# A change to a kernel

A Trainium2 kernel in Tile for eight cores. Each change is traced through the code before it is run; then its result is given, and at the end why.

## The inputs

From the reference program:

~~~python
D_MODEL = 1024
BATCH = 1
SEQ = 2048
DEPTH = 1
CHUNK = 64
WINDOW = 128
WINDOW_CHUNKS = WINDOW // CHUNK
N_Q_HEADS = 8
N_KV_HEADS = 2
Q_PER_KV = N_Q_HEADS // N_KV_HEADS
HEAD_DIM = 64
ATTN_WIDTH = N_Q_HEADS * HEAD_DIM
KV_WIDTH = N_KV_HEADS * HEAD_DIM
SSM_WIDTH = D_MODEL // 2
SSM_GROUP = 16
SSM_GROUPS = SSM_WIDTH // SSM_GROUP
SSM_STATE = 64
DT_MIN = 1e-3
DT_MAX = 1e-1
N_BRANCHES = 2
IN_WIDTH = ATTN_WIDTH + 2 * KV_WIDTH + SSM_WIDTH + N_BRANCHES * D_MODEL
D_FF = 2816
CONV_WIDTH = 3
REL_BUCKETS = 32
REL_MAX_DIST = 128
RMS_EPS = 1e-6
NEG_INF = -1e30
kernel_name = "hybrid_swa_sink_s5_convffn_block"
~~~

The reference program's inputs, by name, type and shape, before any split over the cores:

~~~text
x: bfloat16 [1, 2048, 1024]
w_in: bfloat16 [1, 1024, 3328]
attn_sinks: bfloat16 [1, 8]
w_attn_branch: bfloat16 [1, 512, 1024]
lam_re: bfloat16 [1, 32, 64]
lam_im: bfloat16 [1, 32, 64]
log_dt: bfloat16 [1, 32]
ssm_b_re: bfloat16 [1, 32, 64, 16]
ssm_b_im: bfloat16 [1, 32, 64, 16]
ssm_c_re: bfloat16 [1, 32, 16, 64]
ssm_c_im: bfloat16 [1, 32, 16, 64]
ssm_d: bfloat16 [1, 512]
w_glu: bfloat16 [1, 512, 512]
b_glu: bfloat16 [1, 512]
w_ssm_branch: bfloat16 [1, 512, 1024]
w_out: bfloat16 [1, 1024, 1024]
rel_bias: bfloat16 [32, 8]
norm_mix: bfloat16 [1, 1024]
norm_ffn: bfloat16 [1, 1024]
w_up: bfloat16 [1, 1024, 5632]
conv_w: bfloat16 [1, 3, 5632]
conv_b: bfloat16 [1, 5632]
w_down: bfloat16 [1, 2816, 1024]
norm_final: bfloat16 [1024]
~~~

## The kernel

This version passes the check below. Parts that the changes do not touch are left out, as marked.

~~~python
import math
import ml_dtypes
import numpy as np
import concourse.bass as bass
from concourse import mybir
from concourse import replica_groups as rgp
from concourse.libnrt import CoreAddress
ALL = ("core_a", "core_b", "hbm")
BF = mybir.dt.bfloat16
F32 = mybir.dt.float32
ALU = mybir.AluOpType
ACT = mybir.ActivationFunctionType
AX = mybir.AxisListType
ET = mybir.EngineType
D = 1024
KT = 8
TOK = 256
DFF = 2816
FT = 22
EPS = 1e-6
NEG = -1e30
T = 8
NCH = 256
GROUP = [list(range(8))]
def input_shard_spec():
    return {
        "x": (None, ALL, None),
        "lam_re": (None, ALL, None),
        "lam_im": (None, ALL, None),
        "log_dt": (None, ALL),
        "ssm_b_re": (None, ALL, None, None),
        "ssm_b_im": (None, ALL, None, None),
        "ssm_c_re": (None, ALL, None, None),
        "ssm_c_im": (None, ALL, None, None),
        "ssm_d": (None, ALL),
    }
def _t5_bucket(rel):
    nb, max_exact = 16, 8
    bucket = (rel > 0).astype(np.int32) * nb
    n = np.abs(rel)
    large = max_exact + (
        np.log(np.maximum(n, 1) / max_exact) / np.log(128 / max_exact) * (nb - max_exact)
    ).astype(np.int32)
    large = np.minimum(large, nb - 1)
    return bucket + np.where(n < max_exact, n, large)
def _bc(ap, axis, n):
    a = ap.unsqueeze(axis)
    shape = list(a.shape)
    shape[axis] = n
    return a.broadcast_to(shape)
def kernel(tc, ins, outs):
    nc = tc.nc
    out = outs[0]
    A = {k: ins[k][tuple(slice(None) for _ in ins[k].shape)] for k in ins}
    dve, act, pool_e, pe = nc.vector, nc.scalar, nc.gpsimd, nc.tensor
    bfn = ml_dtypes.bfloat16
    ident_t = nc.inline_tensor(np.eye(128, dtype=np.float32).astype(bfn), name="c_ident")
    ctab = np.zeros((128, NCH + 320), np.float32)
    ctab[:, 0:NCH] = np.arange(NCH)
    rel = np.arange(320) - 191
    ctab[_t5_bucket(rel), NCH + np.arange(320)] = 1.0
    ctab_t = nc.inline_tensor(ctab.astype(bfn), name="c_tab")
    ptab = np.zeros((8, 64, 3), np.float32)
    for r in range(1, 8):
        for p in range(2):
            ptab[r, (r - 1) * 2 + p, p] = 1.0
    ptab[0, :, 2] = NEG
    ptab_t = nc.inline_tensor(ptab.astype(bfn), name="c_ptab")
    bias_dram = nc.dram_tensor("bias_scratch", [64, 8, 320], BF)
    from contextlib import ExitStack
    with ExitStack() as es:
# ... lines 72 to 75 left out
        cur = [mixer.enter_context(tc.sbuf_pool(name="mk", bufs=2))]
        ps = es.enter_context(tc.psum_pool(name="ps", bufs=8))
        es.enter_context(nc.allow_non_contiguous_dma("small parameter loads"))
        def sb(name, shape, dt=F32):
            return cp.tile(shape, dt, name=name)
        def mb(name, shape, dt=F32):
            return mp.tile(shape, dt, name=name)
        def pst(shape, dt=F32, name="pt"):
            return ps.tile(shape, dt, name=name, tag="ps")
        def wk(shape, dt=F32, tag="wk", bufs=2):
            return cur[0].tile(shape, dt, name=tag, tag=tag, bufs=bufs)
        man = es.enter_context(ExitStack())
        man.enter_context(tc.manual_schedule(engines={ET.PE, ET.DVE, ET.Activation, ET.SP, ET.Pool}))
        NP = 9
        x_sb = sb("x_sb", [128, 2, D], BF)
        xv = A["x"][0].rearrange("(t p) d -> p t d", p=128)
        ident = sb("ident", [128, 128], BF)[:]
        iota = mb("iota", [128, NCH], BF)[:]
        onehot = mb("onehot", [32, 320], BF)[:]
        vec_n = mb("vec_n", [8, 128], BF)
        vec_m = mb("vec_m", [12, 128], BF)
        lam_re = mb("lam_re", [128, 2], BF)
        lam_im = mb("lam_im", [128, 2], BF)
        ldt = mb("ldt", [128, 2], BF)
        nc.scalar.dma_start(out=ident, in_=ident_t[:, :])
        nc.sync.dma_start(out=x_sb[:, 0, :], in_=xv[:, 0, :])
        nc.sync.dma_start(out=x_sb[:, 1, :], in_=xv[:, 1, :])
        nc.scalar.dma_start(out=vec_n[:], in_=A["norm_mix"].rearrange("o (k p) -> (o k) p", p=128))
        ldv = A["log_dt"][0:1, :].rearrange("o (a b) -> o b a", b=2)
        for b in range(2):
            nc.gpsimd.dma_start(
                out=ldt[64 * b : 64 * b + 64, :], in_=ldv[:, b, :].broadcast_to([64, 2])
            )
        relb = mb("relb", [32, 8], BF)
        nc.gpsimd.dma_start(out=relb[:], in_=A["rel_bias"][:, :])
        nc.gpsimd.dma_start(out=onehot, in_=ctab_t[0:32, NCH:])
        nc.gpsimd.dma_start(out=iota, in_=ctab_t[:, 0:NCH])
        mhalf = sb("mhalf", [128, 1])
        pool_e.memset(mhalf[:], -0.5)
        zz = mb("zz", [128, 512], BF)
        dve.memset(zz[:], 0.0)
        ones = sb("ones", [128, 128])
        dve.memset(ones[:], 1.0)
        pidv = dve.partition_id()
        prev = dve.snap((pidv + 7) % 8)
        warm = sb("warm", [128, 1])
        act.activation(warm[:], ones[:, 0:1], ACT.Exp)
        ss = mb("ss", [128, 4])
        dve.memset(ss[:], 0.0)
        gx = mb("gx", [128, 2, 2, T, 64], BF)
        dve.memset(gx[:], 0.0)
        ca = mb("ca", [128, 2, 2, NP, 64], BF)
        dve.memset(ca[:], 0.0)
        lall = mb("lall", [128, 8, 64], BF)
        dve.memset(lall[0:64, 0, :], 0.0)
        hst = mb("hst", [128, 2, 2, NCH + 1], BF)
        dve.memset(hst[:, :, :, 0:1], 0.0)
        qpi = mb("qpi", [128, 1])
        dve.memset(qpi[:], math.pi / 2)
        bias = mb("bias", [128, 2, 8, 128], BF)
        def wchunk(view, pool=None, **kw):
            w = (pool or wp).tile([128, 2048], BF, name="w", **(kw or dict(tag="w")))
            k = view.shape[1]
            nc.sync.dma_start(out=w[:].rearrange("p (k n) -> p k n", k=k), in_=view)
            return w[:].rearrange("p (k n) -> p k n", k=k)
        win_v = A["w_in"][0].rearrange("(k p) n -> p k n", p=128)
        def win_chunk(c):
            return wchunk(win_v[:, :, c * 256 : (c + 1) * 256])
        br = mb("br", [128, 2, 16], BF)
        bi = mb("bi", [128, 2, 16], BF)
        w_kv = win_chunk(2)
        w_u = [win_chunk(3), win_chunk(4)]
        nc.sync.dma_start(out=lam_re[:], in_=A["lam_re"][0].rearrange("(a b) p -> (b p) a", b=2))
        nc.sync.dma_start(out=lam_im[:], in_=A["lam_im"][0].rearrange("(a b) p -> (b p) a", b=2))
        nc.sync.dma_start(out=br[:], in_=A["ssm_b_re"][0].rearrange("(a b) p c -> (b p) a c", b=2))
        nc.sync.dma_start(out=bi[:], in_=A["ssm_b_im"][0].rearrange("(a b) p c -> (b p) a c", b=2))
        c2 = mb("c2", [64, 2, 2, 64], BF)
        for j, nm in enumerate(("ssm_c_re", "ssm_c_im")):
            v = A[nm][0].rearrange("g c p -> (g c) p")
            for dup in range(2):
                nc.sync.dma_start(out=c2[:, j, dup, :], in_=v)
        w_q = [wchunk(win_v[:, 4 * i : 4 * i + 4, 0:512]) for i in range(2)]
        w_g = [win_chunk(5)]
        dsk = mb("dsk", [64, 1], BF)
        nc.sync.dma_start(out=dsk[:], in_=A["ssm_d"].rearrange("o c -> c o"))
        w_g.append(win_chunk(6))
        sink_b = mb("sink_b", [128, 8], BF)
        nc.sync.dma_start(out=sink_b[:], in_=A["attn_sinks"][0:1, :].broadcast_to([128, 8]))
        nc.sync.dma_start(out=vec_m[0:8, :], in_=A["norm_ffn"].rearrange("o (k p) -> (o k) p", p=128))
        nc.sync.dma_start(out=vec_m[8:12, :], in_=A["b_glu"].rearrange("o (k p) -> (o k) p", p=128))
        cv_n = sb("cv_n", [44, 4, 128], BF)
        nc.sync.dma_start(out=cv_n[:, 0:3, :], in_=A["conv_w"][0].rearrange("j (k p) -> k j p", p=128))
        nc.sync.dma_start(out=cv_n[:, 3, :], in_=A["conv_b"].rearrange("o (k p) -> (o k) p", p=128))
        def rstd_of(ss, ss_b, name):
            r = sb(name, [128, 1])
            dve.tensor_scalar(r[:], ss, ss_b, D * EPS, ALU.add, ALU.add)
            pool_e.tensor_tensor(r[:], r[:], mhalf[:], ALU.pow)
            return r
        wz = pst([128, 512])
        def pe_warm(n):
            for _ in range(n):
                pe.matmul(wz[:], zz[:, 0:128], zz[:], start=True, stop=True)
        pe_warm(5)
        xps = [pst([128, 4, TOK], BF) for _ in range(2)]
        for t in range(2):
            for k in range(KT):
                pe.transpose(xps[k // 4][:, k % 4, t * 128 : (t + 1) * 128], x_sb[:, t, k * 128 : (k + 1) * 128], ident)
            if t == 0:
                vps = pst([128, 8], BF)
                pe.transpose(vps[:], vec_n[0:8, :], ident[0:8, 0:8])
        pe_warm(2)
        gmix = sb("gmix", [128, 8])
        dve.tensor_copy(gmix[:], vps[:])
        jn0 = wk([128, D], BF, "junk0", 1)
        jn1 = wk([128, D], BF, "junk1", 1)
        act.activation(jn0[:], x_sb[:, 0, :], ACT.Square, accum_out=ss[:, 0:1])
        act.activation(jn0[:, 0:512], x_sb[:, 1, 0:512], ACT.Square, accum_out=ss[:, 2:3])
        rs = [rstd_of(ss[:, 0:1], ss[:, 1:2], "rs0")]
        dve.scalar_tensor_tensor(
            jn1[:, 512:], x_sb[:, 1, 512:], 1.0, x_sb[:, 1, 512:], ALU.mult, ALU.mult, accum_out=ss[:, 3:4]
        )
        rs.append(rstd_of(ss[:, 2:3], ss[:, 3:4], "rs1"))
        TWO_PI = 6.283185
        MAGIC = 12582912.0
        dt = mb("dt", [128, 2])
        xh = mb("xh", [128, KT, TOK], BF)
        xl = wk([128, KT, TOK], BF, "a4", 1)
        xg = wk([128, KT * TOK], F32, "xg", 1)[:].rearrange("p (k t) -> p k t", k=KT)
        def x_hi(eng, k):
            src = xps[k // 4][:, k % 4, :]
            if eng is act:
                act.activation(xh[:, k, :], src, ACT.Copy, scale=gmix[:, k : k + 1])
            else:
                dve.tensor_scalar(xh[:, k, :], src, gmix[:, k : k + 1], None, ALU.mult)
        for k in (1, 3, 5, 6, 7):
            x_hi(act, k)
        for k in (0, 2):
            x_hi(dve, k)
        dg = wk([128, TOK], F32, "qf", 4)[:].rearrange("p (t n) -> p t n", t=2)
        for t in range(2):
            dve.tensor_scalar(dg[:, t, :], ident, rs[t][:], 32.0, ALU.mult, ALU.mult)
        x_hi(dve, 4)
        rs32 = [mb(f"rs32{t}", [128, 1]) for t in range(2)]
        rrow = mb("rrow", [128, TOK])
        hT = mb("hT", [128, KT, TOK], BF)
        k_ps = pst([128, TOK])
        rrow_p = pst([128, TOK])
        KO = (1, 0, 3, 2, 5, 6, 7, 4)
        def k_mm(lo, ks, first, last):
            for k in ks:
                pe.matmul(k_ps[:], w_kv[:, k, 0:128], (xh, xl)[lo][:, k, :], start=first == (lo, k), stop=last == (lo, k))
        k_mm(0, KO[:6], (0, 1), None)
        for t in range(2):
            pe.matmul(rrow_p[:, t * 128 : (t + 1) * 128], ones[:], dg[:, t, :], start=True, stop=True)
        k_mm(0, KO[6:], None, None)
        dve.tensor_copy(rrow[:], rrow_p[:])
        v_sb = mb("v_sb", [128, 4, 128], BF)
        v_ps = pst([128, 2, 128])
        for t in (1, 0):
            for k in KO:
                pe.matmul(
                    v_ps[:, t, :], xh[:, k, t * 128 : (t + 1) * 128], w_kv[:, k, 128:256],
                    start=k == KO[0], stop=k == KO[-1],
                )
        for k in range(KT):
            act.activation(xg[:, k, :], xps[k // 4][:, k % 4, :], ACT.Copy, scale=gmix[:, k : k + 1])
            pool_e.tensor_tensor(xl[:, k, :], xg[:, k, :], xh[:, k, :], ALU.subtract)
            dve.tensor_tensor(hT[:, k, :], xg[:, k, :], rrow[:], ALU.mult)
        for t in range(2):
            dve.tensor_scalar(rs32[t][:], rs[t][:], 32.0, None, ALU.mult)
        ups = []
        def u_mm(c):
            ups.extend(pst([128, TOK]) for _ in range(2))
            for k in range(KT):
                for m in (2 * c, 2 * c + 1):
                    pe.matmul(
                        ups[m][:], w_u[c][:, k, (m % 2) * 128 : (m % 2) * 128 + 128], hT[:, k, :],
                        start=k == 0, stop=k == KT - 1,
                    )
        u_mm(0)
        bp = pst([8, 320])
        pe.matmul(bp[:], relb[:], onehot, start=True, stop=True)
        u_mm(1)
        bv = mb("bv", [8, 320], BF)
        act.activation(bv[:], bp[:], ACT.Copy)
        nc.gpsimd.dma_start(out=bias_dram[:, :, :].rearrange("q h k -> h q k"), in_=_bc(bv[:], 1, 64))
        pid = nc.gpsimd.partition_id()
        ptab_s = sb("ptab_s", [64, 3], BF)
        nc.gpsimd.dma_start(out=ptab_s[:], in_=ptab_t[bass.ds(pid, 1), :, :].rearrange("o k n -> (o k) n"))
        act.activation(dt[:], ldt[:], ACT.Exp)
        xr = mb("xr", [128, 2])
        phi = mb("phi", [128, 2])
        lr = mb("lr", [128, 2])
        li = mb("li", [128, 2])
        t2 = mb("t2", [128, 2])
        t3 = mb("t3", [128, 2])
        dve.tensor_tensor(xr[:], lam_re[:], dt[:], ALU.mult)
        dve.scalar_tensor_tensor(phi[:], lam_im[:], 1.0 / (2.0 * math.pi), dt[:], ALU.mult, ALU.mult)
        kx = mb("kx", [128, 2, NP])
        kc = mb("kc", [128, 2, 2, NP])
        for a in range(2):
            dve.tensor_scalar(kx[:, a, :], iota[:, 0:NP], xr[:, a : a + 1], None, ALU.mult)
        dve.tensor_scalar(t2[:], phi[:], MAGIC, MAGIC, ALU.add, ALU.subtract)
        mag = mb("mag", [128, 2, NP])
        xm = mb("xm", [128, 2])
        dve.tensor_scalar(xm[:], xr[:], 1.0, None, ALU.min)
        dve.tensor_tensor(phi[:], phi[:], t2[:], ALU.subtract)
        th = mb("th", [128, 2])
        act.activation(mag[:], kx[:], ACT.Exp)
        act.activation(th[:], xm[:], ACT.Tanh, scale=0.5)
        dve.tensor_copy(lr[:], lam_re[:])
        dve.tensor_copy(li[:], lam_im[:])
        for a in range(2):
            dve.tensor_scalar(kc[:, 0, a, :], iota[:, 0:NP], phi[:, a : a + 1], None, ALU.mult)
        rk = mb("rk", [128, 2, NP])
        rot = mb("rot", [128, 2, 2, NCH])
        den = mb("den", [128, 2])
        dve.tensor_tensor(den[:], lr[:], lr[:], ALU.mult)
        dve.tensor_scalar(rk[:], kc[:, 0], MAGIC, MAGIC, ALU.add, ALU.subtract)
        dve.tensor_tensor(t2[:], li[:], li[:], ALU.mult)
        dve.tensor_tensor(kc[:, 0], kc[:, 0], rk[:], ALU.subtract)
        act.activation(kc[:, 1], kc[:, 0], ACT.Abs)
        sc_k = mb("sc_k", [128, 2, 2, NP])
        act.activation(sc_k[:, 0], kc[:, 0], ACT.Sin, scale=TWO_PI)
        act.activation(sc_k[:, 1], kc[:, 1], ACT.Sin, scale=-TWO_PI, bias=qpi[:])
        shf = mb("shf", [128, 2])
        act.activation(shf[:], phi[:], ACT.Sin, scale=TWO_PI / 2)
        dve.tensor_tensor(den[:], den[:], t2[:], ALU.add)
        rr = wk([128, 2, NCH], F32, "rw", 1)
        for a in range(2):
            dve.tensor_scalar(rot[:, 0, a, :], iota, kc[:, 0, a, 8:9], None, ALU.mult)
        dve.reciprocal(den[:], den[:])
        dve.tensor_scalar(rr[:], rot[:, 0], MAGIC, MAGIC, ALU.add, ALU.subtract)
        dve.tensor_tensor(rot[:, 0], rot[:, 0], rr[:], ALU.subtract)
        act.activation(rot[:, 1], rot[:, 0], ACT.Abs)
        ES, EC = rot[:, 0], rot[:, 1]
        u_send = wk([128, 1024], BF, "xsend", 1)[:].rearrange("p (r s c) -> p r s c", r=8, s=4)
        u_recv = mb("u_recv", [128, 8, 4, 32], BF)
        for m in (0, 2, 1, 3):
            for hf in range(2):
                src = ups[m][64 * hf : 64 * hf + 64, :].rearrange("p (c j s) -> p s j c", j=4, s=2)
                for s_ in range(2):
                    dst = u_send[64 * (1 - s_) : 64 * (1 - s_) + 64, 2 * m + hf]
                    if m % 2 == 1:
                        dve.tensor_copy(dst, src[:, s_])
                    else:
                        act.activation(dst, src[:, s_], ACT.Copy)
        tick = mb("tick", [1, 16], BF)
        nc.sync.dma_start(out=tick[:, 0:8], in_=u_send[0:1, 7, 3, 0:8])
        k_recv = mb("k_recv", [128, 8, 128], BF)
        v_recv = mb("v_recv", [64, 8, 128], BF)
        coll = ExitStack()
        cc = coll.enter_context(
            tc.collective(replica_groups=GROUP, shared_outs=[u_recv[:], k_recv[:], v_recv[:]], sems=2)
        )
        s_u, s_kv = cc.sems
        inc_u = cc.remote_dma_broadcast_einops(
            u_recv[:].rearrange("p r s c -> p r (s c)"),
            u_send.rearrange("p r s c -> p r (s c)"),
            remote_sem=s_u,
            rearrange="R p S f -> S p R f",
        )
        base = bias_dram[:, :, :]
        toep = bass.AP(base.tensor, 127, [[8 * 320 - 1, 64], [320, 8], [1, 128]])
        for h0 in (0, 64):
            nc.gpsimd.dma_start(out=bias[h0 : h0 + 64, 1], in_=toep)
        qT = mb("qT", [128, 2, 4, TOK], BF)
        w_qp = wk([128, 4096], BF, "a8", 1)[:].rearrange("p (k m kv d) -> p k m kv d", k=KT, m=4, kv=2)
        kk = mb("kk", [128, 2, 64 + TOK], BF)
        k_mm(1, range(KT), None, (1, KT - 1))
        kf = wk([128, TOK], F32, "qf", 4)
        dve.tensor_tensor(kf[:], k_ps[:], rrow[:], ALU.mult)
        act.activation(kk[:, 0, 64:], kf[:], ACT.Copy)
        for t in range(2):
            act.activation(v_sb[:, 2 * t + 1, :], v_ps[:, t, :], ACT.Copy, scale=rs32[t][:])
        act.activation(ES, ES, ACT.Sin, scale=TWO_PI)
        act.activation(EC, EC, ACT.Sin, scale=-TWO_PI, bias=qpi[:])
        cst = mb("cst", [128, 2, 2, 16])
        for ri in range(2):
            ctp = pst([128, 64], BF)
            pe.transpose(ctp[:], c2[:, ri].rearrange("p a b -> p (a b)"), ident[0:64, 0:64])
            for b in range(2):
                P = slice(64 * b, 64 * b + 64)
                act.activation(
                    cst[P, ri], ctp[P, :].rearrange("p (a b c) -> p b a c", a=2, b=2)[:, b], ACT.Copy,
                    scale=(1.0, -1.0)[ri],
                )
        def q_mm(m):
            p = pst([128, TOK])
            for j in range(2 * KT):
                k = j % KT
                src = (xh, xl)[j // KT]
                lw = w_qp[:, k, m].rearrange("p kv d -> p (kv d)")
                pe.matmul(p[:], lw, src[:, k, :], start=j == 0, stop=j == 2 * KT - 1)
            return p
        def q_out(m, p):
            qf = wk([128, TOK], F32, "qf", 4)
            dve.scalar_tensor_tensor(qf[:], p[:], 0.125, rrow[:], ALU.mult, ALU.mult)
            act.activation(qT[:, 0, m, :], qf[:], ACT.Copy)
            return qf
        def q_lo(m, qf):
            pool_e.tensor_tensor(qT[:, 1, m, :], qf[:], qT[:, 0, m, :], ALU.subtract)
        attnT = mb("attnT", [128, 4, TOK], BF)
        mx = mb("mx", [128, 2, 8])
# ... lines 380 to 383 left out
        def att_mm(t):
            lg = [pst([128, 4, 128]) for _ in range(2)]
            lgs[t] = lg
            for m in range(4):
                for n, (qi, ki) in enumerate(((0, 0), (1, 0), (0, 1))):
                    for c in range(2):
                        for kv in range(2):
                            R = slice(64 * kv, 64 * kv + 64)
# ... lines 392 to 396 left out
        def att_max(t):
            ls = wk([128, KT * TOK], F32, "xg", 1)[:, 0:1024] if t == 0 else wk([128, 1024], F32, "ls1", 1)[:]
            ls = ls.rearrange("p (h k) -> p h k", h=8)
            lg = lgs[t]
# ... lines 401 to 411 left out
        def att_exp(t, hs):
            pb, ls = pbs[t]
            for h_ in hs:
                act.activation(
                    pb[:, h_, :], ls[:, h_, :], ACT.Exp, bias=mx[:, t, h_ : h_ + 1],
                    accum_out=sm[:, t, h_ : h_ + 1],
                )
            if 7 in hs:
                act.activation(esk[:, t, :], esk[:, t, :], ACT.Exp)
        def att_norm(t):
            pb = pbs[t][0]
            dve.tensor_tensor(sm[:, t, :], sm[:, t, :], esk[:, t, :], ALU.add)
            dve.tensor_scalar(sm[:, t, :], sm[:, t, :], 0.5, None, ALU.mult)
            dve.reciprocal(sm[:, t, :], sm[:, t, :])
            for h_ in range(8):
                dve.tensor_scalar(pb[:, h_, :], pb[:, h_, :], sm[:, t, h_ : h_ + 1], None, ALU.mult)
        def att_tr(t):
            pb = pbs[t][0]
            p1 = pst([128, 8, 128], BF)
            for h_ in range(8):
                pe.transpose(p1[:, h_, :], pb[:, h_, :], ident)
            pt1 = wk([128, 8, 128], BF, "pt1", 2)
            dve.tensor_copy(pt1[:], p1[:])
            return pt1
        def att_out(t, pt1):
            o = pst([128, 4, 128])
            for kv in range(2):
                C = slice(64 * kv, 64 * kv + 64)
                for c in range(2):
                    for m in range(4):
                        pe.matmul(
                            o[C, m, 64 * c : 64 * c + 64], v_sb[:, 2 * t + c, C],
                            pt1[:, 4 * kv + m, 64 * c : 64 * c + 64], start=True, stop=True,
                        )
            dve.tensor_copy(attnT[:, :, t * 128 : (t + 1) * 128], o[:])
        gates = mb("gates", [128, 16, TOK], BF)
        def gate(m):
            p = pst([128, TOK])
            w = w_g[m // 2]
            for k in range(KT):
                pe.matmul(p[:], w[:, k, (m % 2) * 128 : (m % 2) * 128 + 128], hT[:, k, :], start=k == 0, stop=k == KT - 1)
            act.activation(gates[:, m, :], p[:], ACT.Tanh, scale=0.5)
        for m in range(4):
            gate(m)
        fills = []
        for i in range(2):
            for kv in range(2):
                fills.append(
                    lambda i=i, kv=kv: dve.tensor_copy(
                        w_qp[:, 4 * i : 4 * i + 4, :, kv, :],
                        w_q[i].rearrange("p k (kv m d) -> p kv k m d", kv=2, m=4)[:, kv],
                    )
                )
        v_send = mb("v_send", [64, 128], BF)
        k_send = mb("k_send", [128, 2, 64], BF)
        fills += [
            lambda: dve.tensor_tensor(kk[:, 1, 64:], kf[:], kk[:, 0, 64:], ALU.subtract),
            lambda: dve.tensor_copy(v_send[:], v_sb[64:128, 3, :]),
            lambda: dve.tensor_copy(k_send[:], kk[:, :, TOK:]),
# ... lines 471 to 474 left out
        def fill():
            if fills:
                fills.pop(0)()
# ... lines 478 to 484 left out
        fill()
        dve.scalar_tensor_tensor(e1[:], mag[:, :, 1], 1.0, em[:], ALU.subtract, ALU.subtract)
        fill()
        dve.scalar_tensor_tensor(e1[:], xr[:], 1.0, e1[:], ALU.is_gt, ALU.mult)
# ... lines 489 to 514 left out
        fill()
        dve.tensor_tensor(cf[:, 1], cf[:, 1], t3[:], ALU.subtract)
        fill()
        dve.tensor_tensor(cf[:, 0], cf[:, 0], den[:], ALU.mult)
# ... lines 519 to 529 left out
        )
        nc.sync.dma_start(out=tick[:, 8:16], in_=k_send[0:1, 1, 0:8])
        w_g += [win_chunk(8 + i) for i in range(-1, 5)]
        def rows_chunks(name, n_rows):
            v = A[name][0].rearrange("(k p) n -> p k n", p=128)
            return [wchunk(v[:, 2 * i : 2 * i + 2, :]) for i in range(n_rows // 256)]
        wab_v = A["w_attn_branch"][0].rearrange("(kv m d) n -> kv d m n", kv=2, d=64)
        w_ab = []
        for i in range(2):
            w = wp.tile([128, 2048], BF, name="w", tag="w")
            wv = w[:].rearrange("p (k n) -> p k n", k=2)
            for kv in range(2):
                nc.sync.dma_start(out=wv[64 * kv : 64 * kv + 64], in_=wab_v[kv][:, 2 * i : 2 * i + 2, :])
            w_ab.append(wv)
        w_glu = wchunk(A["w_glu"][0].rearrange("(k p) n -> p k n", p=128))
        w_sb = rows_chunks("w_ssm_branch", 512)
        w_o = rows_chunks("w_out", 1024)
        npi = mb("npi", [128, 2, NP])
        pool_e.tensor_scalar(npi[:], pw[:, 1], -1.0, None, ALU.mult)
        cc.wait_inc(s_u, inc_u, acquire=[u_recv[:]])
        cc.wait_inc(s_kv, inc_kv, acquire=[k_recv[:], v_recv[:]])
        coll.close()
        bb = mb("bb", [128, 2, 2, 16])
        tb = mb("tb", [128, 2, 2, 16])
        cre, cim = _bc(cf[:, 0], 2, 16), _bc(cf[:, 1], 2, 16)
        dve.tensor_tensor(bb[:, 0], br[:], cre, ALU.mult)
        dve.tensor_tensor(tb[:, 0], bi[:], cim, ALU.mult)
        dve.tensor_tensor(bb[:, 1], bi[:], cre, ALU.mult)
        dve.tensor_tensor(tb[:, 1], br[:], cim, ALU.mult)
        dve.tensor_tensor(bb[:, 0], bb[:, 0], tb[:, 0], ALU.subtract)
        dve.tensor_tensor(bb[:, 1], bb[:, 1], tb[:, 1], ALU.add)
        qfs = []
        def gx_mid():
            qfs.append(q_out(0, qps[0]))
        def cprod(eng, o, pre, pim, vre, vim, write, tag, mid=None):
            for ri, (a0, b0, a1, b1) in enumerate(((pre, vre, pim, vim), (pre, vim, pim, vre))):
# ... lines 566 to 569 left out
                for a in range(2):
                    eng.tensor_tensor(q0[:, a], a0[a], b0[a], ALU.mult)
                    eng.tensor_tensor(q1[:, a], a1[a], b1[a], ALU.mult)
                for a in range(2):
                    for b in range(2):
                        P = slice(64 * b, 64 * b + 64)
                        dst = write(ri, a, b)
                        if ri == 0:
                            eng.tensor_tensor(dst, q0[P, a], q1[P, a], ALU.subtract)
                        else:
                            eng.tensor_tensor(dst, q0[P, a], q1[P, a], ALU.add)
        cprod(
            dve,
            [128, 2, T, 16],
            [_bc(pw[:, 0, a, 0:T], 2, 16) for a in range(2)],
            [_bc(pw[:, 1, a, 0:T], 2, 16) for a in range(2)],
            [_bc(bb[:, 0, a], 1, T) for a in range(2)],
            [_bc(bb[:, 1, a], 1, T) for a in range(2)],
            lambda ri, a, b: gx[64 * b : 64 * b + 64, ri, a, :, 16 * (2 * a + b) : 16 * (2 * a + b) + 16],
            "cp",
# ... lines 590 to 594 left out
        for ri in range(2):
            for a in range(2):
# ... lines 597 to 599 left out
                if ri == 0:
                    dve.tensor_copy(wst[:, ri, a], tp[:])
                else:
                    act.activation(wst[:, ri, a], tp[:], ACT.Copy)
        hmask = mb("hmask", [64, 1])
        dve.tensor_copy(hmask[:], ptab_s[:, 2:3])
        dve.tensor_copy(bias[:, 0], bias[:, 1])
        dve.tensor_scalar(bias[0:64, 0, :, 0:64], bias[0:64, 0, :, 0:64], hmask[:], None, ALU.add)
        sink = mb("sink", [128, 8])
        dve.tensor_copy(sink[:], sink_b[:])
        dve.tensor_copy(
            kk[:, :, 0:64], k_recv[:, bass.ds(prev, 1), :].rearrange("p o (a b) -> p (o a) b", a=2)
        )
        dve.tensor_copy(v_sb[0:64, 0, :], v_recv[:, bass.ds(prev, 1), :].rearrange("p o f -> p (o f)"))
        def q_mid():
            for m in range(3):
                q_lo(m, qfs[m])
        cprod(
            pool_e,
            [128, 2, NP, 16],
            [_bc(pw[:, 0, a], 2, 16) for a in range(2)],
            [_bc(npi[:, a], 2, 16) for a in range(2)],
            [_bc(cst[:, 0, a], 1, NP) for a in range(2)],
            [_bc(cst[:, 1, a], 1, NP) for a in range(2)],
            lambda ri, a, b: ca[64 * b : 64 * b + 64, ri, a, :, 16 * (2 * a + b) : 16 * (2 * a + b) + 16],
            "cq",
# ... lines 626 to 628 left out
        for ri in range(2):
            p = pst([128, 2, NCH])
            for a in range(2):
                for j in range(4):
                    pe.matmul(p[:, a, :], wst[:, ri, a, 3 - j, :], u_recv[:, :, j, :], start=j == 0, stop=j == 3)
            sps.append(p)
        Sr, Si = sps[0][:], sps[1][:]
        qps.append(q_mm(3))
        wr = wk([128, 2, NCH], F32, "rw", 1)
        wi = mb("wi", [128, 2, NCH])
        tmp = mb("rtmp", [128, 2, NCH])
        tmp2 = mb("rtmp2", [128, 2, NCH])
        gr = mb("gr", [128, 2, NCH])
        gi = mb("gi", [128, 2, NCH])
        dve.tensor_tensor(wr[:], Sr, EC, ALU.mult)
        dve.tensor_tensor(tmp[:], Si, ES, ALU.mult)
        dve.tensor_tensor(wi[:], Si, EC, ALU.mult)
        dve.tensor_tensor(tmp2[:], Sr, ES, ALU.mult)
        pool_e.tensor_tensor(wi[:], wi[:], tmp2[:], ALU.subtract)
        dve.tensor_tensor(wr[:], wr[:], tmp[:], ALU.add)
        qf3 = q_out(3, qps[3])
        q_lo(3, qf3)
        vps = pst([128, 12], BF)
        pe.transpose(vps[:], vec_m[:], ident[0:12, 0:12])
        vecs = sb("vecs", [128, 12])
        act.activation(vecs[:, 0:8], vps[:, 0:8], ACT.Copy, scale=32.0)
        bgh = sb("bgh", [128, 4])
        act.activation(bgh[:], vps[:, 8:12], ACT.Copy, scale=0.5)
        cvp = pst([128, 4, 44], BF)
        for j in range(4):
            pe.transpose(cvp[:, j, :], cv_n[:, j, :], ident[0:44, 0:44])
        cv = sb("cv", [128, 4, 44])
        act.activation(cv[:], cvp[:], ACT.Copy)
        gate(4)
        gate(5)
        att_mm(0)
        att_mm(1)
        r8 = [mag[:, a, 8:9].broadcast_to([128, NCH]) for a in range(2)]
        for a in range(2):
            dve.tensor_tensor_scan(gr[:, a, :], r8[a], wr[:, a, :], 0.0, ALU.mult, ALU.add)
        for a in range(2):
            dve.tensor_tensor_scan(gi[:, a, :], r8[a], wi[:, a, :], 0.0, ALU.mult, ALU.add)
        pool_e.tensor_tensor(wi[:], gr[:], ES, ALU.mult)
        pool_e.tensor_tensor(wr[:], gi[:], EC, ALU.mult)
        gate(6)
        lp = pst([64, T * 64])
        n = 0
        for a in range(2):
            for ri in range(2):
                pe.matmul(lp[:], gx[:, ri, a, 0, :], ca[:, ri, a, 0:T, :].rearrange("p l c -> p (l c)"), start=n == 0, stop=n == 3)
                n += 1
        act.activation(lall[0:64, 2:8, :], lp[:, 64 : 7 * 64].rearrange("p (l c) -> p l c", c=64), ACT.Copy)
        act.activation(lall[64:128, 1:8, :], lp[:, 64:].rearrange("p (l c) -> p l c", c=64), ACT.Copy)
        att_max(0)
        gate(7)
# ... lines 684 to 697 left out
        dve.tensor_tensor(tmp2[:], gi[:], ES, ALU.mult)
        dve.tensor_tensor(hst[:, 0, :, 1:], tmp[:], tmp2[:], ALU.subtract)
        dve.tensor_tensor(hst[:, 1, :, 1:], wr[:], wi[:], ALU.add)
        att_norm(0)
        y_send = wk([128, 1024], BF, "xsend", 1)[:].rearrange("p (r c t) -> p r c t", r=8, c=32)
        y_recv = mb("y_recv", [128, 8, 32, 4], BF)
        ysv = y_send.rearrange("p r c t -> p (r c) t")
        for tau in range(4):
            p = pst([128, NCH])
            for j in range(tau + 1):
                d_ = tau - j
                pe.matmul(
                    p[:], lall[:, 2 * d_ : 2 * d_ + 2, :].rearrange("p l c -> p (l c)"), u_recv[:, :, j, :],
                    start=j == 0, stop=False,
                )
            for a in range(2):
                for ri in range(2):
                    pe.matmul(
                        p[:],
                        ca[:, ri, a, 2 * tau + 1 : 2 * tau + 3, :].rearrange("p l c -> p (l c)"),
                        hst[:, ri, a, 0:NCH],
                        start=False,
                        stop=a == 1 and ri == 1,
# ... lines 721 to 740 left out
        def ab(m):
            p = pst([128, TOK])
            for k in range(4):
                pe.matmul(p[:], w_ab[k // 2][:, k % 2, m * 128 : (m + 1) * 128], attnT[:, k, :], start=k == 0, stop=k == 3)
            dve.scalar_tensor_tensor(m1[:, m, :], gates[:, m, :], 1.0, p[:], ALU.add, ALU.mult)
# ... lines 746 to 750 left out
        for b in range(2):
            for q in range(2):
                o, i = y2v[64 * b : 64 * b + 64, q], yrv[64 * q : 64 * q + 64, b]
                if b == 0:
                    dve.tensor_copy(o, i)
                else:
                    act.activation(o, i, ACT.Copy)
        ab(4)
        ab(5)
        yb = mb("yb", [128, 4, TOK], BF)
        for m in range(4):
# ... lines 762 to 764 left out
            tg = wk([128, TOK], BF, "tg", 2)
            act.activation(tg[:], p[:], ACT.Tanh, scale=0.5, bias=bgh[:, m : m + 1])
            dve.scalar_tensor_tensor(yb[:, m, :], tg[:], 1.0, y2[:, m, :], ALU.add, ALU.mult)
        ab(6)
        ab(7)
        mixT = wk([128, KT, TOK], BF, "a4", 1)
        for m in range(8):
            p = pst([128, TOK])
# ... lines 773 to 776 left out
            dve.tensor_tensor(mixT[:, m, :], m1[:, m, :], m2[:], ALU.add)
        x2 = sb("x2", [128, 2, D])
        h2T = sb("h2T", [128, KT, TOK + 2], BF)
        hal_s = sb("hal_s", [16, D], BF)
        h2s = {}
        ss2 = mb("ss2", [128, 4])
        dve.memset(ss2[:], 0.0)
        def out_mm(t, hf, p=None, ks=range(KT)):
            S = slice(hf * 512, (hf + 1) * 512)
            if p is None:
                p = pst([128, 512])
            for k in ks:
                pe.matmul(
                    p[:], mixT[:, k, t * 128 : (t + 1) * 128], w_o[k // 2][:, k % 2, S],
                    start=k == 0, stop=k == KT - 1,
                )
            return p
        def out_x2(t, hf, p):
            S = slice(hf * 512, (hf + 1) * 512)
            dve.scalar_tensor_tensor(x2[:, t, S], p[:], 0.25, x_sb[:, t, S], ALU.mult, ALU.add)
            jn = wk([128, D], BF, f"junk{t}", 1)
            act.activation(jn[:, 0:512], x2[:, t, S], ACT.Square, accum_out=ss2[:, 2 * t + hf : 2 * t + hf + 1])
        def out_norm(t):
            r = rstd_of(ss2[:, 2 * t : 2 * t + 1], ss2[:, 2 * t + 1 : 2 * t + 2], f"rs2{t}")
            h2 = wk([128, D], BF, "h", 2)
            h2s[t] = h2
            act.activation(h2[:, 512:], x2[:, t, 512:], ACT.Copy, scale=r[:])
            dve.tensor_scalar(h2[:, 0:512], x2[:, t, 0:512], r[:], None, ALU.mult)
        def h2_tr(t):
            for hf in range(2):
                tp = pst([128, 4, 128], BF)
                for k in range(4):
                    kk_ = 4 * hf + k
                    pe.transpose(tp[:, k, :], h2s[t][:, kk_ * 128 : (kk_ + 1) * 128], ident)
                c = slice(2 + t * 128, 2 + (t + 1) * 128)
                if hf == 0:
                    for k in (0, 2):
                        dve.tensor_tensor(h2T[:, k : k + 2, c], tp[:, k : k + 2, :], _bc(vecs[:, k : k + 2], 2, 128), ALU.mult)
                else:
                    for k in range(4):
                        act.activation(h2T[:, 4 + k, c], tp[:, k, :], ACT.Copy, scale=vecs[:, 4 + k : 5 + k])
        for hf in range(2):
            out_x2(1, hf, out_mm(1, hf))
        out_norm(1)
        with tc.collective(replica_groups=GROUP, shared_outs=[hal_s[:]], sems=1) as cc:
# ... lines 822 to 827 left out
            h2_tr(1)
            out_mm(0, 1, op[1], range(5, KT))
            out_x2(0, 1, op[1])
            out_norm(0)
# ... lines 832 to 837 left out
        nfin = fp.tile([128, D], BF, name="nfin")
        w_up, w_dn = [], []
        for c in range(11):
            wv = wchunk(wup_v[:, :, c * 256 : (c + 1) * 256])
            wg = wchunk(wup_v[:, :, DFF + c * 256 : DFF + (c + 1) * 256])
            w_up.append((wv, wg))
            if c == 1:
                nc.sync.dma_start(out=nfin[:], in_=A["norm_final"].unsqueeze(0).broadcast_to([128, D]))
            if c > 1:
                w_dn.append(wchunk(wdn_v[:, 2 * c - 4 : 2 * c - 2, :], fp, tag=f"wd{c - 2}"))
        for c in (9, 10):
            w_dn.append(wchunk(wdn_v[:, 2 * c : 2 * c + 2, :], fp, tag=f"wd{c}"))
        gT = fp.tile([128, FT, TOK], BF, name="gT")
        def up_mm(p, i, side, c0, c1):
            w = w_up[i // 2][side]
            for k in range(KT):
                pe.matmul(
                    p[:, c0:c1], w[:, k, (i % 2) * 128 : (i % 2) * 128 + 128], h2T[:, k, c0:c1],
                    start=k == 0, stop=k == KT - 1,
                )
        ups = {}
        early = [(i // 2, i % 2) for i in range(6)]
        def early_mm(e):
            ups[e] = pst([128, TOK + 2])
            up_mm(ups[e], *e, 130, TOK + 2)
# ... lines 863 to 871 left out
        def flush():
            if pend:
                i, val, gt = pend.pop()
                gg = wk([128, TOK], BF, "gg", 3)
                act.activation(gg[:], gt[:], ACT.Gelu_apprx_tanh)
                pool_e.tensor_tensor(gT[:, i, :], gg[:], val[:], ALU.mult)
        o_recv = fp.tile([128, 8, D], BF, name="o_recv")
        o_h = [fp.tile([128, 512], BF, name=f"o_h{g}") for g in range(2)]
        o_rech = [fp.tile([64, 8, D], BF, name=f"o_rech{g}") for g in range(2)]
# ... lines 881 to 911 left out
        nf32 = fp.tile([128, D], BF, name="nf32")
        pool_e.tensor_scalar(nf32[:], nfin[:], 32.0, None, ALU.mult)
        nfs = fp.tile([128, 512], BF, name="nfs")
        x2s = [fp.tile([128, 512], F32, name=f"x2s{g}") for g in range(2)]
        for h in range(2):
            H, C = slice(64 * h, 64 * h + 64), slice(512 * h, 512 * h + 512)
# ... lines 918 to 920 left out
        both = fp.tile([128, 128], F32, name="both")
# ... lines 922 to 969 left out
        for n in range(2):
            S = slice(n * 512, (n + 1) * 512)
# ... lines 972 to 983 left out
        def finish_half(g, y3n, ssh, pieces):
            rsum = pst([128, 1])
            for j in range(pieces):
                pe.matmul(rsum[:], both[:], ssh[:, j : j + 1], start=j == 0, stop=j == pieces - 1)
            r = sb(f"rsh{g}", [128, 1])
            dve.tensor_scalar(r[:], rsum[:], D * EPS, None, ALU.add)
            pool_e.tensor_tensor(r[:], r[:], mhalf[:], ALU.pow)
            act.activation(o_h[g][:, 0:192], y3n[:, 0:192], ACT.Copy, scale=r[:])
            dve.tensor_scalar(o_h[g][:, 192:], y3n[:, 192:], r[:], None, ALU.mult)
            gather(1 + g)
        for g in range(2):
# ... lines 995 to 999 left out
            for n, (c0, c1) in enumerate(pieces):
# ... lines 1001 to 1009 left out
                S = slice(c0, c1)
# ... lines 1011 to 1016 left out
        for n, bs in enumerate(batches):
            for a, b in bs:
# ... lines 1019 to 1021 left out
                else:
                    if a == 1:
                        for h in range(2):
                            C = slice(512 * h, 512 * h + 512)
# ... lines 1026 to 1029 left out
~~~

## The check

Each version is built for the chip and then run in the instruction-level simulator with its race detector on. The run must end, and the outputs must be finite and agree with the reference within bounds. A version can fail by a data race, a semaphore race, a deadlock, NaN or inf, wrong values, a read of memory that it has not written, or a refusal by the build. The simulator fills memory that was never written with NaN and refuses most reads of bytes that still belong to an earlier tile. Tile gives a tile its slot at its first write; tiles of one tag take their slots in the order in which the code first writes them, while other ready work may be reordered; a deadlock over slots is found when the kernel is built. The race detector takes semaphore waits and drains, with what follows from them, as order. Queue order serves between TensorE's matmuls and transposes, except in the row-tile case below; on another engine it does not order a compute instruction's write after an earlier compute instruction's read, whatever the distance. It also counts as data races, when nothing orders them, two engines on one PSUM bank and 32-partition quadrant, reads included; two matmuls from different row tiles of one tiling mode into one bank and quadrant; and two Pool instructions in which different Q7 cores both read or both write the same 16 partitions, the cores being counted from each operand's start partition. A wait on an engine's compute instruction covers its earlier compute instructions. Most reads of SBUF or PSUM bytes last written under another tensor's name are refused, padding included.

## Change 1, to the kernel above

~~~diff
--- before.py
+++ after.py
@@ -106,12 +106,14 @@
             nc.gpsimd.dma_start(
                 out=ldt[64 * b : 64 * b + 64, :], in_=ldv[:, b, :].broadcast_to([64, 2])
             )
+        nc.gpsimd.dma_start(out=lam_re[:], in_=A["lam_re"][0].rearrange("(a b) p -> (b p) a", b=2))
+        nc.gpsimd.dma_start(out=lam_im[:], in_=A["lam_im"][0].rearrange("(a b) p -> (b p) a", b=2))
+        nc.gpsimd.dma_start(out=iota, in_=ctab_t[:, 0:NCH])
         relb = mb("relb", [32, 8], BF)
         nc.gpsimd.dma_start(out=relb[:], in_=A["rel_bias"][:, :])
         nc.gpsimd.dma_start(out=onehot, in_=ctab_t[0:32, NCH:])
-        nc.gpsimd.dma_start(out=iota, in_=ctab_t[:, 0:NCH])
         mhalf = sb("mhalf", [128, 1])
-        pool_e.memset(mhalf[:], -0.5)
+        dve.memset(mhalf[:], -0.5)
         zz = mb("zz", [128, 512], BF)
         dve.memset(zz[:], 0.0)
         ones = sb("ones", [128, 128])
@@ -145,8 +147,6 @@
         bi = mb("bi", [128, 2, 16], BF)
         w_kv = win_chunk(2)
         w_u = [win_chunk(3), win_chunk(4)]
-        nc.sync.dma_start(out=lam_re[:], in_=A["lam_re"][0].rearrange("(a b) p -> (b p) a", b=2))
-        nc.sync.dma_start(out=lam_im[:], in_=A["lam_im"][0].rearrange("(a b) p -> (b p) a", b=2))
         nc.sync.dma_start(out=br[:], in_=A["ssm_b_re"][0].rearrange("(a b) p c -> (b p) a c", b=2))
         nc.sync.dma_start(out=bi[:], in_=A["ssm_b_im"][0].rearrange("(a b) p c -> (b p) a c", b=2))
         c2 = mb("c2", [64, 2, 2, 64], BF)
@@ -209,18 +209,18 @@
                 dve.tensor_scalar(xh[:, k, :], src, gmix[:, k : k + 1], None, ALU.mult)
         for k in (1, 3, 5, 6, 7):
             x_hi(act, k)
-        for k in (0, 2):
-            x_hi(dve, k)
+        x_hi(dve, 0)
         dg = wk([128, TOK], F32, "qf", 4)[:].rearrange("p (t n) -> p t n", t=2)
         for t in range(2):
             dve.tensor_scalar(dg[:, t, :], ident, rs[t][:], 32.0, ALU.mult, ALU.mult)
+        x_hi(dve, 2)
         x_hi(dve, 4)
         rs32 = [mb(f"rs32{t}", [128, 1]) for t in range(2)]
         rrow = mb("rrow", [128, TOK])
         hT = mb("hT", [128, KT, TOK], BF)
         k_ps = pst([128, TOK])
         rrow_p = pst([128, TOK])
-        KO = (1, 0, 3, 2, 5, 6, 7, 4)
+        KO = (1, 0, 3, 5, 2, 6, 7, 4)
         def k_mm(lo, ks, first, last):
             for k in ks:
                 pe.matmul(k_ps[:], w_kv[:, k, 0:128], (xh, xl)[lo][:, k, :], start=first == (lo, k), stop=last == (lo, k))
@@ -237,32 +237,49 @@
                     v_ps[:, t, :], xh[:, k, t * 128 : (t + 1) * 128], w_kv[:, k, 128:256],
                     start=k == KO[0], stop=k == KO[-1],
                 )
+        act.activation(dt[:], ldt[:], ACT.Exp)
+        def x_g(k):
+            act.activation(xg[:, k, :], xps[k // 4][:, k % 4, :], ACT.Copy, scale=gmix[:, k : k + 1])
+        def x_lo(k):
+            pool_e.tensor_tensor(xl[:, k, :], xg[:, k, :], xh[:, k, :], ALU.subtract)
+        def h_t(eng, k):
+            eng.tensor_tensor(hT[:, k, :], xg[:, k, :], rrow[:], ALU.mult)
         for k in range(KT):
-            act.activation(xg[:, k, :], xps[k // 4][:, k % 4, :], ACT.Copy, scale=gmix[:, k : k + 1])
-            pool_e.tensor_tensor(xl[:, k, :], xg[:, k, :], xh[:, k, :], ALU.subtract)
-            dve.tensor_tensor(hT[:, k, :], xg[:, k, :], rrow[:], ALU.mult)
-        for t in range(2):
-            dve.tensor_scalar(rs32[t][:], rs[t][:], 32.0, None, ALU.mult)
+            x_g(k)
+        for k in range(4):
+            x_lo(k)
+        h_t(pool_e, 6)
+        h_t(pool_e, 7)
+        for k in range(4, KT):
+            x_lo(k)
+        u_send = wk([128, 1024], BF, "xsend", 1)[:].rearrange("p (r s c) -> p r s c", r=8, s=4)
+        u_recv = mb("u_recv", [128, 8, 4, 32], BF)
         ups = []
         def u_mm(c):
             ups.extend(pst([128, TOK]) for _ in range(2))
-            for k in range(KT):
+            for k in KO if c == 0 else range(KT):
                 for m in (2 * c, 2 * c + 1):
                     pe.matmul(
-                        ups[m][:], w_u[c][:, k, (m % 2) * 128 : (m % 2) * 128 + 128], hT[:, k, :],
-                        start=k == 0, stop=k == KT - 1,
+                        ups[m][:], w_u[c][:, k, (m % 2) * 128 : (m % 2) * 128 + 128], (xh, hT)[c][:, k, :],
+                        start=k == (KO[0], 0)[c], stop=k == (KO[-1], KT - 1)[c],
                     )
+        def u_out(m):
+            for hf in range(2):
+                H = slice(64 * hf, 64 * hf + 64)
+                src = ups[m][H, :].rearrange("p (c j s) -> p s j c", j=4, s=2)
+                rsc = rrow[H, :].rearrange("p (c j s) -> p s j c", j=4, s=2)
+                for s_ in range(2):
+                    dst = u_send[64 * (1 - s_) : 64 * (1 - s_) + 64, 2 * m + hf]
+                    if m < 2:
+                        dve.tensor_tensor(dst, src[:, s_], rsc[:, s_], ALU.mult)
+                    else:
+                        act.activation(dst, src[:, s_], ACT.Copy)
         u_mm(0)
         bp = pst([8, 320])
         pe.matmul(bp[:], relb[:], onehot, start=True, stop=True)
         u_mm(1)
         bv = mb("bv", [8, 320], BF)
         act.activation(bv[:], bp[:], ACT.Copy)
-        nc.gpsimd.dma_start(out=bias_dram[:, :, :].rearrange("q h k -> h q k"), in_=_bc(bv[:], 1, 64))
-        pid = nc.gpsimd.partition_id()
-        ptab_s = sb("ptab_s", [64, 3], BF)
-        nc.gpsimd.dma_start(out=ptab_s[:], in_=ptab_t[bass.ds(pid, 1), :, :].rearrange("o k n -> (o k) n"))
-        act.activation(dt[:], ldt[:], ACT.Exp)
         xr = mb("xr", [128, 2])
         phi = mb("phi", [128, 2])
         lr = mb("lr", [128, 2])
@@ -294,6 +311,8 @@
         dve.tensor_scalar(rk[:], kc[:, 0], MAGIC, MAGIC, ALU.add, ALU.subtract)
         dve.tensor_tensor(t2[:], li[:], li[:], ALU.mult)
         dve.tensor_tensor(kc[:, 0], kc[:, 0], rk[:], ALU.subtract)
+        for k in range(6):
+            h_t(dve, k)
         act.activation(kc[:, 1], kc[:, 0], ACT.Abs)
         sc_k = mb("sc_k", [128, 2, 2, NP])
         act.activation(sc_k[:, 0], kc[:, 0], ACT.Sin, scale=TWO_PI)
@@ -301,6 +320,16 @@
         shf = mb("shf", [128, 2])
         act.activation(shf[:], phi[:], ACT.Sin, scale=TWO_PI / 2)
         dve.tensor_tensor(den[:], den[:], t2[:], ALU.add)
+        for t in range(2):
+            dve.tensor_scalar(rs32[t][:], rs[t][:], 32.0, None, ALU.mult)
+        u_out(0)
+        u_out(1)
+        u_out(2)
+        u_out(3)
+        nc.gpsimd.dma_start(out=bias_dram[:, :, :].rearrange("q h k -> h q k"), in_=_bc(bv[:], 1, 64))
+        pid = nc.gpsimd.partition_id()
+        ptab_s = sb("ptab_s", [64, 3], BF)
+        nc.gpsimd.dma_start(out=ptab_s[:], in_=ptab_t[bass.ds(pid, 1), :, :].rearrange("o k n -> (o k) n"))
         rr = wk([128, 2, NCH], F32, "rw", 1)
         for a in range(2):
             dve.tensor_scalar(rot[:, 0, a, :], iota, kc[:, 0, a, 8:9], None, ALU.mult)
@@ -309,17 +338,6 @@
         dve.tensor_tensor(rot[:, 0], rot[:, 0], rr[:], ALU.subtract)
         act.activation(rot[:, 1], rot[:, 0], ACT.Abs)
         ES, EC = rot[:, 0], rot[:, 1]
-        u_send = wk([128, 1024], BF, "xsend", 1)[:].rearrange("p (r s c) -> p r s c", r=8, s=4)
-        u_recv = mb("u_recv", [128, 8, 4, 32], BF)
-        for m in (0, 2, 1, 3):
-            for hf in range(2):
-                src = ups[m][64 * hf : 64 * hf + 64, :].rearrange("p (c j s) -> p s j c", j=4, s=2)
-                for s_ in range(2):
-                    dst = u_send[64 * (1 - s_) : 64 * (1 - s_) + 64, 2 * m + hf]
-                    if m % 2 == 1:
-                        dve.tensor_copy(dst, src[:, s_])
-                    else:
-                        act.activation(dst, src[:, s_], ACT.Copy)
         tick = mb("tick", [1, 16], BF)
         nc.sync.dma_start(out=tick[:, 0:8], in_=u_send[0:1, 7, 3, 0:8])
         k_recv = mb("k_recv", [128, 8, 128], BF)
~~~

### Trace

1. The diff, in order.
 - `lam_re`, `lam_im` loads move from the sync queue to gpsimd; the `iota` load moves ahead of `relb`.
 - `mhalf` memset moves from Pool to DVE.
 - `x_hi(dve, 2)` moves behind the two `dg` writes (tag `qf`); `KO` becomes (1, 0, 3, 5, 2, 6, 7, 4).
 - The `dt` Exp moves up on ACT. The xg/xl/hT loop splits into `x_g`, `x_lo`, `h_t`: Pool makes hT 6 and 7, DVE makes 0..5 later.
 - `u_send` (tag `xsend`) and `u_recv` are created earlier; `u_mm(0)` reads `xh` in `KO` order; new `u_out` evacuates `ups`, m 0 and 1 with a multiply by `rrow`.
 - The `bias_dram` and `ptab_s` DMAs, `rs32` and the u evacuation move.

2. Moved loads. `lam_re` and `lam_im` are BF tiles [128, 2] made before the new lines, and their views are textually the same. The sync queue already loaded them, and only SWDGE may cast, so no cast is involved. Each moves 256 elements of 2 bytes, far from any descriptor limit, inside `allow_non_contiguous_dma`. Their first readers are `xr` and `phi` on DVE, later in the text. `iota` is first read by `kx`. The writers precede the readers, and Tile supplies the DMA semaphores.

3. `mhalf`. `dve.memset(mhalf[:], -0.5)` writes an fp32 SBUF tile. The first reader is `pool_e.tensor_tensor(r[:], r[:], mhalf[:], ALU.pow)` in `rstd_of`, now across engines. Tile tracks that read after write. DVE does not wait for Pool before the memset, so there is no cycle.

4. `KO`. `k_mm(0, KO[:6], (0, 1), None)` runs k = 1, 0, 3, 5, 2, 6; start fires at k = 1, the first trip. The rest are 7, 4, then `k_mm(1, ...)` stops at (1, 7). All eight k appear once. `v_ps` starts at `KO[0]` = 1 and stops at `KO[-1]` = 4 for t = 1, then for t = 0 in the same bank. The second start clears the has_written bits of that bank, but the t = 1 sum is already complete and its data stays; the Trainium skill's PSUM page says first_mm clears bits, not data. That closes.

5. `u_mm(0)`: does the start flag meet the first trip? For c = 0, `start=k == (KO[0], 0)[c]` is k == 1, first in `KO`; stop is k == 4, last. The middle trip k = 5 has neither. For c = 1, `range(KT)` starts at 0 and stops at 7. `ups[0]` and `ups[1]` are separate PSUM tiles, hence separate banks, so interleaving m does not clear the partner's bits. `(xh, hT)[c][:, k, :]` is [128, 256] BF in both cases. `xh` is written for k = 0, 2, 4 on DVE and 1, 3, 5, 6, 7 on ACT, all before.

6. Values of u. `hT` is xg * rrow, where xg = x * gmix in fp32. Now m 0 and 1 use bf16(x * gmix), summed in fp32, then times `rrow`. `rrow` comes from an all-ones matrix against a diagonal of rs*32, so every partition holds the same row over tokens, and the scale per token commutes with the sum over channels. One bf16 rounding of the operand is replaced by one bf16 rounding. m 2 and 3 use `hT`, already scaled, and are copied without a factor. No scale is applied twice or lost.

7. `u_out` shapes. For m = 0, hf = 0: src is rows 0..63, 256 columns viewed as p, s=2, j=4, c=32; `src[:, 0]` is [64, 4, 32]. `rsc[:, 0]` has the same indexing and shape, and dst `u_send[64:128, 0]` is [64, 4, 32]. For m = 3, hf = 1, s_ = 1: dst is `u_send[0:64, 7]`. The r index covers 0..7, each with both halves, so `u_send` is completely written before the broadcast. The DVE op has one PSUM and one SBUF input, both starting at partition 64*hf; at most one PSUM input is allowed, and the hang condition needs two SBUF tensor inputs. The output at the other half is the same partition shift as in the former copy. Legal.

8. Pool as an h_t engine. `h_t(pool_e, 6)` reads `xg` and `rrow` in SBUF and writes `hT`, so PSUM is not touched. All operands begin at partition 0 with 128 partitions, so each Q7 core keeps its own 16. DVE writes hT 0..5: all eight slices are made, each once, before `u_mm(1)` in the text. The later gate matmuls read them too. `x_lo` runs over 0..3 and 4..7, all before `k_mm(1, range(KT), ...)`.

9. PSUM slots: does a wait cycle arise now that `u_mm(0)` runs before the `xps` tiles need be drained? First writes: wz, xps0, xps1, vps, k_ps, rrow_p, v_ps, ups0 fill eight. Take the severe case that unseen lines keep wz live: ups1 takes vps (released by the `gmix` copy), bp takes rrow_p (released by the `rrow` copy), ups2 and ups3 need xps0 and xps1. Their last readers are `x_g(0..7)` on ACT, ahead of `bv` on that queue, and depend on `gmix`, `xps` and the `xg` slot. None needs ups2. No cycle; afterwards `ctp` takes bp's slot and an evacuated ups slot.

10. Engine queues. ACT: x_hi, dt Exp (waits for `ldt`), x_g 0..7, bv (waits for bp on PE), mag, th, then Abs of kc. DVE: rrow, xr (needs dt), phi, kx, ..., `kc[:, 0]` subtract, h_t 0..5, den, rs32, u_out(0), u_out(1). None of DVE's work before h_t needs mag or th. PE: u_mm(0), bp, u_mm(1), which waits for h_t 0..5 and Pool's 6, 7. ACT's u_out(2), u_out(3) wait on u_mm(1). Pool: x_lo 0..3, h_t 6 (waits for rrow), and so on. Every arrow points forward in the text.

11. PSUM collisions and hazards. `x_hi(dve, 2)` reads bank xps0 and `x_hi(dve, 4)` reads xps1, while ACT's x_g and x_hi read them too. Such a read pair does raise PSUM_COLLISION on the chip if concurrent; Tile's bank tracker orders same-bank pairs of two engines. u_out on DVE reads ups0/ups1 while ACT reads ups2/ups3: different banks. The writes to `u_send` by DVE and ACT cover disjoint r.

12. Moved DMAs and `rs32`. The `bias_dram` write is still ahead of the `toep` read and after `bv`; `ptab_s` is written long before `hmask` reads it. `rs32` is written before the `v_sb` activations. `tick` reads `u_send[0:1, 7, ...]` after u_out(3). `rr` still precedes its `rw` successor, and `xsend` goes u_send then y_send. `u_recv` keeps its tag-free tile and its waits on `s_u`. Tile space does not grow. Hidden parts of `cprod`, `att_mm`, `att_max` and `gather` are untouched by the diff.

13. Weighing. No fault follows from the printed lines. The riskiest new access is DVE's read of `ups[0]` and `ups[1]` with the late `rrow` factor; it is closed by `if m < 2: dve.tensor_tensor(dst, src[:, s_], rsc[:, s_], ALU.mult)`, matching exactly the pair that `(xh, hT)[c]` leaves unscaled. The forecast is that the version passes, with some reserve for the slot schedule.

Verdict before the run: it passes the check (chance of passing: 88 in 100).

### Result

The version read memory that it had not written, or went out of bounds.

~~~text
concourse.bass_interp.WorkerFailure: Worker process crashed during simulation: 1 (exit code 1), 2 (exit code 1), 3 (exit code 1), 4 (exit code 1), 5 (exit code 1), 6 (exit code 1), 7 (exit code 1), 8 (exit code 1)
Worker 1 raised RuntimeError: Attempt to read data for sbuf tensor hT_246 (id: 53) accessed memory that's uninitialized
(The other workers' errors are in this exception's `raised`, and on stderr.)
~~~

## Trying a fix

Worker 1 reports a read of uninitialized bytes of sbuf tensor `hT_246` (id 53); all eight workers crashed, and the reading instruction is not named. Step 8 is wrong about order. Before the call `u_mm(1)` only `h_t(pool_e, 6)` and `h_t(pool_e, 7)` have written `hT`; the added `for k in range(6): h_t(dve, k)` stands later, behind `kc[:, 0]`'s subtraction. With c = 1 the matmuls begin at k = 0, so they read six unwritten slices. A later write gives them no wait. A repair must place those writes before the matmuls in the text. Moving only `u_mm(1)` behind the loop keeps the new DVE order; hoisting the loop would undo it. The printed gates and the moved `dt`, `rs32` and `u_send` reads already follow their writes.

~~~diff
--- before.py
+++ after.py
@@ -278,5 +278,4 @@
         bp = pst([8, 320])
         pe.matmul(bp[:], relb[:], onehot, start=True, stop=True)
-        u_mm(1)
         bv = mb("bv", [8, 320], BF)
         act.activation(bv[:], bp[:], ACT.Copy)
@@ -314,4 +313,5 @@
         for k in range(6):
             h_t(dve, k)
+        u_mm(1)
         act.activation(kc[:, 1], kc[:, 0], ACT.Abs)
         sc_k = mb("sc_k", [128, 2, 2, NP])
~~~

All eight slices of `hT` now precede `u_mm(1)`, so each matmul waits for its DVE or Pool writer. PE still runs `u_mm(0)`, `bp`, `u_mm(1)`, because no PE instruction lies between the two places. `u_out(2)` and `u_out(3)` still follow. No tile is added, and the order of PSUM first writes is unchanged. The remaining risk is a hidden fault in the new `u_out` or a value bound that the crash concealed. Chance of passing: 88 in 100.

The patched version passed the check.

The pass confirms that the unwritten `hT` slices were the fault and that no second one stood behind it in this check; the patched version was not run on a chip. The patch cures the fault: the `u_mm(1)` matmuls now depend on all eight writes. PE's own order is unchanged, and no part of the change is given up. Hoisting the `h_t(dve, k)` loop above `u_mm(1)` would also serve, at the price of the new DVE order.

## Why change 1 failed

Tile derives dependencies from the order in which instructions are traced: a read traced before its write gets no wait on it, and the later write is ordered after the read. Before the change, one loop wrote every `hT` slice ahead of `u_mm(0)`. A chip is harmed too: the matmuls read stale SBUF for six of eight slices, so the second half of u is wrong there.

The trace in hindsight. Step 8 went wrong: "all eight slices are made, each once, before `u_mm(1)` in the text". The diff shows `u_mm(1)` as a context line in the hunk just above the one that adds the `h_t(dve, k)` loop; placing the two lines in order would have shown it. The same false order carries step 10, where PE's "u_mm(1), which waits for h_t 0..5" names a wait that cannot exist, and "Every arrow points forward in the text" is false for this one. Step 6 inherits it for m 2 and 3.

Step 9 checked slots around `u_mm(1)` without asking who had filled its operand. Step 13's "No fault follows from the printed lines" is false as well, since both the call and the later loop are printed. Of the deciding steps, 4 on `KO` and `v_ps` and 5 on the start flags hold against the code.

To carry over. When a change under Tile moves a write down or a read up, by splitting a loop or otherwise, place each write against every read that needs it in traced order, because a read traced first gets no wait on the later write.
